# A change to a kernel

A Trainium2 kernel in raw Bass. Each change is traced through the code before it is run; then its result is given, and at the end why.

## The inputs

From the reference program:

~~~python
D_MODEL = 1024
BATCH = 1
SEQ = 256
DEPTH = 2
CTX_LEN = 256
GRID_W = 64
FN_GROUPS = 4
FN_GROUP_DIM = 128
FN_WIDTH = FN_GROUPS * FN_GROUP_DIM
DA_HEADS = 4
DA_HEAD_DIM = 64
DA_V_DIM = 2 * DA_HEAD_DIM
DA_QK_WIDTH = DA_HEADS * 2 * DA_HEAD_DIM
DA_V_WIDTH = DA_HEADS * DA_V_DIM
DA_Q_BLOCK = 128
NA_HEADS = 8
NA_HEAD_DIM = 64
NA_WIDTH = NA_HEADS * NA_HEAD_DIM
NA_ROWS = 8
NA_COLS = 16
NA_Q_BLOCK_W = 16
NA_K_BLOCK_W = 32
ROPE_THETA = 10000.0
ROPE_AXIS_DIM = DA_HEAD_DIM // 2
N_BRANCH = 3
PROJ_SPLITS = (
    FN_WIDTH,
    FN_WIDTH + DA_QK_WIDTH,
    FN_WIDTH + 2 * DA_QK_WIDTH,
    FN_WIDTH + 2 * DA_QK_WIDTH + DA_V_WIDTH,
    FN_WIDTH + 2 * DA_QK_WIDTH + DA_V_WIDTH + NA_WIDTH,
    FN_WIDTH + 2 * DA_QK_WIDTH + DA_V_WIDTH + 2 * NA_WIDTH,
    FN_WIDTH + 2 * DA_QK_WIDTH + DA_V_WIDTH + 3 * NA_WIDTH,
)
PROJ_WIDTH = PROJ_SPLITS[-1] + N_BRANCH * D_MODEL
D_FF = 2816
CONV_W = 3
N_MOD = 6
NORM_EPS = 1e-6
SUBLN_EPS = 1e-5
NEG_INF = -1e30
def setup_inputs(seed=0):
    out = dict(first_inputs(seed))
    for name, value in second_inputs(seed + 1).items():
        if name != "x":
            out[name + "_2"] = value
    return out
def setup_inputs(seed=0):
    import zlib
    import numpy as np
    out = dict(_drawn_inputs(seed))
    spreads = {}
    factors = {'g_mix': 8.0,
     'g_ffn': 5.57,
     'b_gate': 8.0,
     'lam': 3.034,
     'subln_g': 8.0,
     'rpb': 8.0,
     'conv_b': 5.706,
     'ffn1_norm_2': 4.843,
     'mix_norm_2': 3.89,
     'ffn2_norm_2': 6.025,
     'kv_norm_2': 8.0,
     'nsa_k_norm_2': 8.0,
     'cmp_pos_k_2': 8.0,
     'cmp_pos_v_2': 24.592,
     'nsa_q_norm_2': 8.0}
    for name, (base, spread) in spreads.items():
        noise = np.random.default_rng([zlib.crc32(name.encode()), seed]).standard_normal(out[name].shape)
        drawn = base * np.exp(spread * noise) if base else spread * noise
        out[name] = __import__('jax').numpy.asarray(drawn.astype(out[name].dtype))
    for name, factor in factors.items():
        out[name] = (out[name] * factor).astype(out[name].dtype)
    return out
~~~

## The kernel

This version passes the check below. Parts that the changes do not touch are left out, as marked.

~~~python
import itertools
import math
import numpy as np
import concourse.bass as bass
from concourse import mybir
from contextlib import ExitStack
F32 = mybir.dt.float32
F32R = mybir.dt.float32r
ALU = mybir.AluOpType
ACT = mybir.ActivationFunctionType
AX = mybir.AxisListType
NR = 3
NW = 4
SLAB = 2048
# ... lines 15 to 17 left out
for _l in range(2):
    _SMALL += [(f"b_ada{_l}", 48), (f"g_mix{_l}", 8), (f"g_ffn{_l}", 8), (f"b_gate{_l}", 24),
               (f"subln_g{_l}", 1), (f"conv_w{_l}", 132), (f"conv_b{_l}", 44), (f"lam{_l}", 4),
               (f"ffn1_norm{_l}", 8), (f"mix_norm{_l}", 8), (f"ffn2_norm{_l}", 8)]
_SMALL += [("g_final", 8), ("kv_norm", 8), ("k_norm", 3), ("q_norm", 1), ("pos_k", 16), ("pos_v", 16)]
SM = {}
_at = 0
for _n, _w in _SMALL:
    SM[_n] = (_at, _at + _w)
    _at += _w
# ... lines 28 to 35 stand in the diff
        out[n] = (base, base + w)
        base += w
    return out, base
# ... lines 39 to 45 stand in the diff
    def wait(self, tokens):
        for t in tokens:
            if t is None:
                continue
            if isinstance(t, list):
                self.wait(t)
                continue
            sem, value = t
            if self.seen.get(id(sem), 0) < value:
                self.seen[id(sem)] = value
                self.items.append(("wait", sem, value))
    def __call__(self, fn, *after):
        self.wait(after)
        self.items.append(("inc", fn, self.sem, 1))
        self.n += 1
        return (self.sem, self.n)
    def quiet(self, fn, *after):
        self.wait(after)
        self.items.append(("run", fn))
    def last(self):
        return (self.sem, self.n) if self.n else None
    def play(self, eng):
        for it in self.items:
# ... lines 69 to 79 left out
        self.ap, self.free = ap, []
class Slab:
    pass
def _emit(nc, mem, dram, plan):
    dry = plan is None
    plan = [] if dry else plan
    S, V, P, G, SP = (Queue(mem["sem"][n]) for n in ("act", "dve", "pe", "pool", "sp"))
    H, AH, AL, BH, BL, Y, F = (mem[n] for n in ("H", "AH", "AL", "BH", "BL", "Y", "F"))
    TMP, SQ, RS, BI, PV, CC, CX = (mem[n] for n in ("TMP", "SQ", "RS", "BI", "PV", "CC", "CX"))
    MOD, G1, G2, ST, LM, SC = (mem[n] for n in ("MOD", "G1", "G2", "ST", "LM", "SC"))
    RAWB, WH, WL, GT = mem["RAWB"], mem["WH"], mem["WL"], mem["GT"]
    act, dve, pe = nc.scalar, nc.vector, nc.tensor
    stt = dve.scalar_tensor_tensor
    def mark(name):
        MARKS.append((name, sum(x[0] != 'wait' for x in P.items)))
    def sm(name, i=0, n=None):
        a, b = SM[name]
        return PV[:, a + i:(a + i + n if n else b)]
    def cc(name):
        a, b = OC[name]
# ... lines 100 to 106 stand in the diff
    def side_load(dst, src, *after):
        sem = mem["side"][side_n[0]]
        side_n[0] += 1
        G.wait(after)
        G.items.append(("inc", lambda: nc.gpsimd.dma_start(dst, src), sem, 16))
        return (sem, 16)
    banks = [Bank(b) for b in mem["banks"]]
    bank_n = [0]
    def bank():
        while all(b.free is None for b in banks):
            tick()
        while banks[bank_n[0] % 8].free is None:
            bank_n[0] += 1
        b = banks[bank_n[0] % 8]
        bank_n[0] += 1
        b.was, b.free = b.free, None
        return b
    class Ring:
        def __init__(self, aps, free=()):
            self.t = [Bank(a) for a in aps]
            for t in self.t:
                t.free = list(free)
            self.i = 0
        def take(self):
            while all(t.free is None for t in self.t):
                assert put_off, "ring held"
                tick()
            while self.t[self.i % len(self.t)].free is None:
                self.i += 1
            b = self.t[self.i % len(self.t)]
            self.i += 1
            b.was, b.free = b.free, None
            return b
    tmps = Ring([TMP[:, i, :] for i in range(4)])
    sqs = Ring([SQ[:, i, :] for i in range(2)])
    gts = Ring([GT[:, i, :] for i in range(2)])
    loaded, slabs = {}, {}
    raw_free = [[] for _ in range(NR)]
# ... lines 145 to 147 left out
    def emit_load(j):
# ... lines 149 to 151 left out
        slot = j % NR
        dst = RAWB[:, slot, 0:kt * cols].rearrange("p (k c) -> p k c", k=kt)
        sem = mem["rawsem"][slot]
        SP.wait([raw_free[slot]])
        SP.items.append(("inc", lambda: nc.sync.dma_start(dst, src), sem, 16))
        loaded[j] = (sem, 16 * (j // NR + 1))
        s = Slab()
        s.j, s.raw, s.kt, s.cols, s.ready, s.pieces = j, dst, kt, cols, loaded[j], []
        slabs[j] = s
    def emit_split(j, i):
        s = slabs[j]
        k0, k1, c0, c1 = plan[j][3][i]
# ... lines 164 to 167 left out
        raw = s.raw[:, k0:k1, c0:c1]
        p = Slab()
        p.w, p.kt = w, k1 - k0
        p.hi = WH[:, w, 0:n].rearrange("p (k c) -> p k c", k=k1 - k0)
        p.lo = WL[:, w, 0:n].rearrange("p (k c) -> p k c", k=k1 - k0)
        t = S(lambda: act.activation(p.hi, raw, ACT.Copy), s.ready, w_free[w])
        p.ready = V(lambda: dve.tensor_tensor(p.lo, raw, p.hi.bitcast(F32), ALU.subtract), t)
# ... lines 175 to 178 left out
    def slab(src, kt, cols, cuts=()):
        j = cur[0]
        cur[0] += 1
        if dry:
            plan.append((src, kt, cols, cuts))
            emit_load(j)
        if j == 0 and not dry:
            for i in range(NR):
                emit_load(i)
        return slabs[j]
    def piece(s, i):
        while split_next[0] < len(plan):
            k, m = split_next
            if m >= len(plan[k][3]):
                split_next[:] = [k + 1, 0]
                continue
            if k not in loaded or w_busy[w_count[0] % NW]:
                break
            emit_split(k, m)
            split_next[1] = m + 1
        return s.pieces[i]
    def done(p, tok):
        w_free[p.w] = [tok]
        w_busy[p.w] = False
    def raw_done(s, tok):
        raw_free[s.j % NR] = [tok]
        emit_load(s.j + NR)
    def w_src(w, k0, kt, c0, cols):
        return w[k0 * 128:(k0 + kt) * 128, c0:c0 + cols].rearrange("(k p) c -> p k c", p=128)
    def products(out, terms, after, start=True, stop=True):
        terms = list(terms)
        n = len(terms)
        tok = None
        P.wait(after)
        for i, (a, b, *w) in enumerate(terms):
            P.wait(w)
            f = (lambda a=a, b=b, i=i: pe.matmul(out, a, b, start=start and i == 0,
                                                  stop=stop and i == n - 1))
            if i == n - 1:
                tok = P(f)
            else:
                P.quiet(f)
        return tok
    def split_terms(s, c0, xh, xl, after, k_of=lambda k: k):
# ... lines 223 to 228 left out
    def tick():
        for _ in range(len(put_off)):
            if put_off:
                put_off.pop(0)()
    def later(ticks, f):
        put_off.append(f if ticks == 1 else lambda: later(ticks - 1, f))
# ... lines 235 to 250 left out
    def gemm(w, col0, ncols, T, xh, xl, after, evac, kt=8, k0=0, width=256, fine=True):
# ... lines 252 to 266 left out
    def gemm_tok(w, col0, ncols, tiles, after, evac, A=slice(0, 512), fine=True):
        for c in range(0, ncols, 256):
            s = slab(w_src(w, 0, 8, col0 + c, 256), 8, 256, [(0, 4, 0, 256), (4, 8, 0, 256)])
            ps = [piece(s, 0), piece(s, 1)]
            for i, tt in enumerate(tiles):
                b = bank()
                def terms():
# ... lines 274 to 303 left out
        b.free = [t]
        t = V(lambda: dve.reciprocal(RS[:, 0:T], RS[:, 0:T]), t)
        return S(lambda: act.activation(RS[:, 0:T], RS[:, 0:T], ACT.Sqrt), t)
    class Norm:
        def __init__(self, T, at_once=False):
            self.T, self.b, self.n, self.square = T, None, 0, None
            if at_once:
                for k in range(8):
                    self.add(k)
        def add(self, k):
            T, q = self.T, sqs.take()
# ... lines 315 to 317 left out
        def sum(self):
            if self.square is None:
# ... lines 320 to 322 left out
            if self.b is None:
                self.b = bank()
            self.n += 1
            b = self.b
            self.t = P(lambda: pe.matmul(b.ap[:, 0:T], ones, q.ap[:, 0:T], start=i == 0, stop=i == 7),
                       ts, b.was if i == 0 else None, t_cc)
# ... lines 329 to 331 left out
        def whole(self, gain, out):
            self.sum()
            for k in range(8):
                V(_stt_norm(stt, out(k), H, RS, k, 0, self.T, gain), self.tr)
        def split(self, segs, last_use, a0=0):
            self.sum()
            ready = Each()
            for k in range(8):
                m = tmps.take()
                for c0, c1, gain, shift in segs:
                    tv = V(_stt_norm(stt, m.ap[:, c0:c1], H, RS, k, c0, c1, gain), self.tr, m.was)
                for c0, c1, gain, shift in segs:
                    bias = shift(k) if shift else 0.0
                    dh, dl = AH[:, k, a0 + c0:a0 + c1], AL[:, k, a0 + c0:a0 + c1]
                    th = S(_act_id(act, dh, m.ap[:, c0:c1], bias), tv, last_use)
                    if shift:
                        tl = V(_stt_lo(stt, dl, m.ap[:, c0:c1], bias, dh), th)
                    else:
                        tl = V(_sub(dve, dl, m.ap[:, c0:c1], dh.bitcast(F32)), th)
                m.free = [tl]
                ready.append(tl)
            return ready
    t_pv = side_load(PV[:, :], dram["small"])
    t_cc = side_load(CC[:, :], dram["consts"])
    t_x = [side_load(H[:, :, 0:256], dram["xT"]), side_load(H[:, :, 256:512], dram["ctxT"])]
# ... lines 357 to 388 stand in the diff
        def turn():
            tb = bank()
            for i in range(nk):
                f = (lambda i=i: pe.transpose(tb.ap[:, i * 128:i * 128 + 128], w.ap[:, i * 128:i * 128 + 128], ident))
                if i < nk - 1:
                    P.quiet(f, t_w, tb.was)
                else:
                    t = P(f, t_w, tb.was)
            w.free = [t]
            pt = sqs.take()
            t1 = S(lambda: act.activation(pt.ap[:, 0:nk * 128], tb.ap[:, 0:nk * 128], ACT.Copy), t, pt.was)
            tb.free = [t1]
            def out():
                o, was = out_ps()
                t2 = products(o, [(v_at(i), pt.ap[:, i * 128:i * 128 + 128]) for i in range(nk)], [t1, was])
                pt.free = [t2]
                then(t2)
            later(1, out)
        later(1, turn)
# ... lines 408 to 410 left out
    def run_units(units, first):
        for u in units:
            tick()
            first(u)
            yield
    mark("ada0")
    finish(ada(0, 0, 16))
    S.wait([t_cc, t_x])
    V.wait([t_cc, t_x])
    def layer(l, nrm):
        T = 512 if l == 0 else 256
        nq = T // 128
        w_in = dram["w_in"][l]
# ... lines 424 to 429 left out
        t_a = nrm.split([(0, 256, lambda k: G1[:, l, k, 0:1], mod(l, 0, 0)),
                         (256, 512, lambda k: G1[:, l, k, 1:2], mod(l, 0, 1))], P.last())
        lv = sm(f"lam{l}")[0:64, :].rearrange("p (a b) -> p a b", b=2)
        pp = ST[0:64, 20:22]
        t = V(lambda: dve.tensor_tensor(pp, lv[:, :, 0], lv[:, :, 1], ALU.mult))
        lb = bank()
        t = P(lambda: pe.matmul(lb.ap[:, 0:2], ones[0:64, :], pp, start=True, stop=True), t, lb.was)
        t = S(lambda: act.activation(ST[:, 22:24], lb.ap[:, 0:2], ACT.Exp), t, V.last())
        lb.free = [t]
        t_lam = V(lambda: dve.tensor_scalar(LM[:, 0:1], ST[:, 23:24], ST[:, 22:23], -lam_init,
                                            ALU.subtract, ALU.add), t)
        def merge(branch, wname, boff, t_b):
            for np_ in range(4):
                gt = []
                def ev_gate(n, ps, t, b):
                    g = gts.take()
                    bias = sm(f"b_gate{l}", branch * 8 + np_ * 2 + n, 1)
# ... lines 447 to 463 left out
        fprev = [P.last(), S.last(), V.last()]
# ... lines 465 to 470 left out
        def tok_dft(g):
            for tt in range(nq):
                b = bank()
                t = products(b.ap[:, 0:256], [(F[:, g, tt * 128:tt * 128 + 128], csm)], [t_u, t_c1, b.was])
                dst = yf[:, tt, g, :]
                b.free = [V(lambda b=b, dst=dst: dve.tensor_copy(dst, b.ap[:, 0:256]), t, fprev)]
            return V.last()
        def seq_dft(g, t_y):
            b = bank()
            for s_ in range(T // 256):
                terms = []
# ... lines 482 to 496 left out
        fprev = [P.last(), S.last(), V.last()]
        def ev_rope(dst_of, scale, n_all):
            def ev(n, ps, t, b):
                dst = dst_of(n)
                t = S(lambda: act.activation(dst[:, 0:n_all], ps, ACT.Copy, scale=scale), t, fprev)
                def rotate():
                    b = bank()
                    tp = products(b.ap[:, 0:256], [(cx(O1, "rot"), dst[:, 0:256])], [t, t_c1, b.was])
                    def add():
                        m1, m2 = tmps.take(), tmps.take()
                        V(lambda: dve.tensor_tensor(m1.ap[:, 0:256], dst[:, 0:256], cx(O1, "cos"), ALU.mult), tp, m1.was)
                        tb = V(lambda: dve.tensor_tensor(m2.ap[:, 0:256], b.ap[:, 0:256], cx(O1, "sin"), ALU.mult), m2.was)
# ... lines 509 to 529 left out
        def da1(u):
            h, qt = u
            while h // 2 not in have:
                next(filler, None)
            n0 = 0 if qt < 2 else 256
# ... lines 535 to 550 left out
        def subln(h):
            q = sqs.take()
            t = S(lambda: act.activation(q.ap[:, 0:T], q_of(h)[:, 0:T], ACT.Square), q.was, S.last())
            def sums():
# ... lines 555 to 557 left out
                def scale():
# ... lines 559 to 565 left out
        def da2(u, st):
            h, qt = u
# ... lines 568 to 590 left out
        fprev = [P.last(), S.last(), V.last()]
# ... lines 592 to 609 left out
        def load_bias(h):
            dst = BI[:, (h % 2) * 512:(h % 2) * 512 + 512]
# ... lines 612 to 614 left out
        def na1(u):
            h, qt = u
            while h // 4 not in have:
                next(filler, None)
            n0 = 0 if qt < 2 else 256
# ... lines 620 to 638 left out
        def na2(u, st):
            h, qt = u
# ... lines 641 to 706 left out
    def ffn(w_up, w_down, T, xa, xl, t_a, up, pair, res, hook):
        chunks = [list(range(c, min(c + 4, 22))) for c in range(0, 22, 4)]
        half_free = [P.last(), P.last()]
        ready = {}
        def do_up(ci):
            base = (ci % 2) * 4
            ready[ci] = Each()
            for a0 in range(0, len(chunks[ci]), 2):
                h0 = chunks[ci][a0]
                store = []
                for part in range(2):
                    s = slab(w_src(w_up, 0, 8, part * DFF + h0 * 128, 256), 8, 256, [(0, 8, 0, 128), (0, 8, 128, 256)])
                    for j in range(2):
                        p = piece(s, j)
                        b = bank()
                        ps = b.ap[:, 0:T]
                        t = products(ps, split_terms(p, 0, xa, xl, t_a), [b.was, p.ready])
                        done(p, t)
                        tick()
                        b.free = up(part * 22 + h0 + j, store)(ps, t)
                    if part == 0:
                        yield
                for j in range(2):
                    ready[ci].append(pair(base + a0 + j, store[j], store[2 + j], half_free[ci % 2]))
                yield
        def do_down(ci, hook=None):
            base = (ci % 2) * 4
            kt = len(chunks[ci])
            for c in range(2):
                s = slab(w_src(w_down, chunks[ci][0], kt, c * 512, 512), kt, 512, [(0, kt, 0, 256), (0, kt, 256, 512)])
                for j in range(4):
                    if j % 2 == 0:
                        p = piece(s, j // 2)
                    b = bank()
                    ps = b.ap[:, 0:T]
                    t = products(ps, split_terms(p, j % 2 * 128, lambda k: BH[:, base + k, 0:T],
                                                 lambda k: BL[:, base + k, 0:T], ready[ci]), [b.was, p.ready])
                    if j % 2:
                        done(p, t)
                    tick()
                    b.free = res(c * 4 + j, ps, t, b, hook)
                half_free[ci % 2] = t
                yield
        for ci in range(len(chunks)):
            yield from do_up(ci)
            if ci:
                yield from do_down(ci - 1)
        yield from do_down(len(chunks) - 1, hook)
    nrm = layer(0, Norm(512, True))
    nrm = layer(1, nrm)
# ... lines 757 to 763 stand in the diff
    xl2 = lambda k: AL[:, k, T:2 * T]
    bh = lambda k: BH[:, k, 0:T]
    bl = lambda k: BL[:, k, 0:T]
    FF = F[:, :, :].rearrange("p a b -> p (a b)")
    YY = Y[:, :, :].rearrange("p a b -> p (a b)")
    def gains(name):
        return [(0, 256, lambda k: sm(name, k, 1), None)]
    def swiglu(w1, w2, t_a, nrm):
        wide = Ring([Y[:, 5 + i // 2, (i % 2) * 256:(i % 2) * 256 + 256] for i in range(6)]
                    + [H[:, i, 256:512] for i in range(4)], [P.last(), S.last(), V.last()])
        def up(tile, store):
            def ev(ps, t):
                if tile < 22:
                    m = wide.take()
                    t = S(lambda: act.activation(m.ap, ps, ACT.Silu), t, m.was)
# ... lines 779 to 781 left out
                t = V(lambda: dve.tensor_tensor(a.ap, a.ap, ps, ALU.mult), t, ta)
# ... lines 783 to 785 left out
        def pair(dst, a, bb, free):
            m, t = bb
            t = split_to(BH[:, dst, 0:T], BL[:, dst, 0:T], m.ap, t, free)
            m.free = [t]
            return t
        def res(n, ps, t, b, hook=None):
            h = H[:, n, 0:T]
            t = V(lambda: stt(h, ps, 0.5, h, ALU.mult, ALU.add), t, V.last())
            if hook:
                hook.add(n)
            return [t]
        yield from ffn(w1, w2, T, xa, xl, t_a, up, pair, res, nrm)
    def add_res(hook):
        def ev(n, ps, t, b):
            h = H[:, n, 0:T]
            t = V(lambda: dve.tensor_tensor(h, ps, h, ALU.add), t, V.last())
            hook.add(n)
# ... lines 803 to 805 left out
    t_a = Norm(T, True).split(gains("ffn1_norm0"), P.last())
    nrm = Norm(T)
    finish(swiglu(dram["f1_in"][0], dram["f1_out"][0], t_a, nrm))
    mark("sb_proj")
    t_a = nrm.split(gains("mix_norm0"), P.last())
    fprev = [P.last(), S.last(), V.last()]
    wq = dram["sb_qkv"][0]
    def ev_sq(n0):
        def ev(n, ps, t, b):
            dst = FF[:, (n0 + n) * 256:(n0 + n) * 256 + 256]
            if n0 < 8:
                return [S(lambda: act.activation(dst, ps, ACT.Copy, scale=0.125), t, fprev)]
            return [V(lambda: dve.tensor_copy(dst, ps), t, fprev)]
        return ev
    def ev_sv(tt, c, ps, t):
        dst = FF[:, 4096 + tt * 1024 + c:4096 + tt * 1024 + c + 256]
        return [S(lambda: act.activation(dst, ps, ACT.Copy), t, fprev)]
    have = {}
    def sb_qk(j):
        yield from gemm(wq, 256 * j, 256, T, xa, xl, t_a, ev_sq(2 * j))
        yield from gemm(wq, 1024 + 256 * j, 256, T, xa, xl, t_a, ev_sq(8 + 2 * j))
        have[j] = [V.last(), S.last()]
# ... lines 828 to 837 stand in the diff
    def sb1(h):
        while h // 4 not in have:
            next(sb_fill, None)
        r = slice((h % 2) * 64, (h % 2) * 64 + 64)
        q = FF[r, (h // 2) * 256:(h // 2) * 256 + 256]
        k = FF[r, 2048 + (h // 2) * 256:2048 + (h // 2) * 256 + 256]
        b = bank()
        products(b.ap[:, 0:256], [(k[:, 0:128], q)], [b.was, have[h // 4]])
        t = products(b.ap[:, 256:384], [(k[:, 128:256], q[:, 128:256])], [])
        z = b.ap[:, 0:384]
        e, ls, L = ys.take(), ys.take(), ys.take()
        t = S(lambda: act.activation(e.ap, z, ACT.Abs), t, e.was)
        t = S(lambda: act.activation(e.ap, e.ap, ACT.Exp, scale=-1.0), t)
        t = S(lambda: act.activation(e.ap, e.ap, ACT.Ln, bias=1.0), t)
        t = V(lambda: stt(ls.ap, z, 0.0, e.ap, ALU.min, ALU.subtract), t, ls.was)
        e.free = [t]
        t = V(lambda: dve.tensor_tensor(L.ap, ls.ap, z, ALU.subtract), t, L.was)
        b.free = [t]
        t = V(lambda: dve.tensor_tensor(ends(L.ap), ends(L.ap), past2, ALU.mult), t, t_c2)
        later(2, lambda: sb2(h, (ls, L, t)))
    def sb2(h, st):
        ls, L, t = st
        b = bank()
        P.quiet(lambda: pe.matmul(b.ap[:, 0:256], tri, L.ap[:, 0:256], start=True, stop=False), t, b.was)
        P.quiet(lambda: pe.matmul(b.ap[:, 128:256], ones, L.ap[:, 256:384], start=False, stop=True))
        t = P(lambda: pe.matmul(b.ap[:, 256:384], tri, L.ap[:, 256:384], start=True, stop=True))
        L.free = [t]
        t = V(lambda: dve.tensor_tensor(ls.ap, b.ap[:, 0:384], ls.ap, ALU.add), t)
        b.free = [t]
        t = S(lambda: act.activation(ls.ap, ls.ap, ACT.Exp), t)
        t = V(lambda: dve.tensor_tensor(ends(ls.ap), ends(ls.ap), past2, ALU.mult), t)
        def out():
            if h % 2 == 0:
                sbo[h // 2] = bank()
            ob = sbo[h // 2]
            r = slice((h % 2) * 64, (h % 2) * 64 + 64)
            v = lambda tt: FF[:, 4096 + tt * 1024 + h * 64:4096 + tt * 1024 + h * 64 + 64]
            P.quiet(lambda: pe.matmul(ob.ap[r, 0:256], v(0), ls.ap[:, 0:256], start=True, stop=False), t, ob.was, t_v)
            t1 = P(lambda: pe.matmul(ob.ap[r, 128:256], v(1), ls.ap[:, 256:384], start=False, stop=True))
            ls.free = [t1]
            if h % 2:
# ... lines 879 to 885 stand in the diff
    mark("sb_out")
    nrm = Norm(T)
    finish(gemm(dram["sb_out"][0], 0, 1024, T, bh, bl, t_o, add_res(nrm)))
    mark("ffn2_0")
    t_a = nrm.split(gains("ffn2_norm0"), P.last())
    nrm = Norm(T)
    finish(swiglu(dram["f2_in"][0], dram["f2_out"][0], t_a, nrm))
    mark("kv_ffn1_1")
    t_a = nrm.split(gains("ffn1_norm1"), P.last())
    t_a2 = nrm.split(gains("kv_norm"), P.last(), a0=256)
# ... lines 896 to 900 left out
    VC = FF[0:15, 3136:3392].rearrange("p (g d) -> p g d", g=4)
    X2 = [FF[:, 4096 + i * 1024:5120 + i * 1024].rearrange("p (g t) -> p g t", g=4) for i in range(2)]
    BK = [YY[:, i * 960:i * 960 + 960] for i in range(2)]
    HID = [YY[:, 1920 + i * 120:2040 + i * 120].rearrange("p (a c) -> p a c", a=2) for i in range(2)]
    W2 = [YY[:, 2160 + i * 128:2288 + i * 128].rearrange("p (a c) -> p a c", a=2) for i in range(2)]
    fprev = [P.last(), S.last(), V.last()]
    t_w2 = [side_load(W2[i], dram[n].rearrange("(a p) c -> p a c", p=128), fprev) for i, n in enumerate(("k_w2", "v_w2"))]
    wkv = dram["w_kv"]
    hn = Ring([H[:, 4 + i, 256:512] for i in range(4)], fprev)
    def ev_x2(i):
        def ev(n, ps, t, b):
            for a in range(2):
                S(lambda a=a: act.activation(X2[i][0:64, 2 * n + a, :], ps[a * 64:a * 64 + 64, :], ACT.Copy), t, fprev)
            for a in range(2):
                V(lambda a=a: dve.tensor_copy(X2[i][64:128, 2 * n + a, 0:255], ps[a * 64:a * 64 + 64, 1:256]),
                  S.last(), fprev)
            return [S.last(), V.last()]
        return ev
    def head_norm_rope(ps, T_, gcol, cosn, sinn, rot, t_in, rows, ones_, finish_, ps_bank):
        q = sqs.take()
        t0 = S(lambda: act.activation(q.ap[0:rows, 0:T_], ps, ACT.Square), t_in, q.was)
        def sums():
            b = bank()
            t1 = products(b.ap[0:rows, 0:T_], [(ones_, q.ap[0:rows, 0:T_])], [t0, b.was])
            q.free = [t1]
            def scale():
                rs = RS[0:rows, 0:T_]
                t = V(lambda: dve.tensor_scalar(rs, b.ap[0:rows, 0:T_], 1.0 / 64, 1e-6, ALU.mult, ALU.add), t1, V.last())
# ... lines 929 to 931 left out
                m = hn.take()
# ... lines 933 to 935 left out
                def rotate():
                    b2 = bank()
                    t3 = products(b2.ap[0:rows, 0:T_], [(rot, x)], [t2, b2.was, t_c2])
                    def add():
# ... lines 940 to 965 left out
    def kv_phase():
        A2 = slice(256, 512)
        yield from gemm(wkv, 0, 256, T, xa2, xl2, t_a2, ev_x2(0), fine=False)
        yield from gemm(wkv, 256, 256, T, xa2, xl2, t_a2, ev_x2(1), fine=False)
        t_x2 = [S.last(), V.last()]
        for i, n in enumerate(("pos_k", "pos_v")):
            bk = BK[i].rearrange("p (k g n) -> p g n k", k=16, g=4)
            pos = sm(n)
            for g in range(4):
                for half in range(2):
                    src = X2[i][:, g, half * 16:half * 16 + 240].rearrange("p (n k two) -> p n k two", n=15, k=8)[:, :, :, 0]
                    add = pos[:, None, half * 8:half * 8 + 8].to_broadcast([128, 15, 8])
                    dst = bk[:, g, :, half * 8:half * 8 + 8]
                    t_bk = V(lambda src=src, add=add, dst=dst: dve.tensor_tensor(dst, src, add, ALU.add), t_x2, fprev)
            yield
        yield from gemm_tok(wkv, 768, 256, range(2), t_a2, ev_val(VS), A=A2, fine=False)
        for i, n in enumerate(("k_w1", "v_w1")):
            bs = [bank(), bank()]
            for half in range(2):
                s = slab(w_src(dram[n], half * 8, 8, 0, 256), 8, 256)
                for j in range(2):
                    terms = [(s.raw[:, k, j * 128:j * 128 + 128], BK[i][:, (half * 8 + k) * 60:(half * 8 + k) * 60 + 60])
# ... lines 988 to 994 left out
        yield from gemm(wkv, 512, 256, T, xa2, xl2, t_a2, ev_key(K2S, 1), fine=False)
# ... lines 996 to 1001 left out
        head_norm_rope(kb.ap[0:64, 0:60], 60, sm("k_norm", 0, 1)[0:64, :], cx(O2, "cosc")[0:64, :], cx(O2, "sinc")[0:64, :],
                       cx(O2, "rot2")[0:64, 0:64], t, 64, ones[0:64, 0:64], fin_kc, kb)
        vb = bank()
        for g in range(4):
            t = products(vb.ap[0:15, g * 64:g * 64 + 64], [(HID[1][:, j, g * 15:g * 15 + 15], W2[1][:, j, :]) for j in range(2)],
                         [t_hid, t_w2, vb.was])
        vb.free = [V(lambda: dve.tensor_copy(FF[0:15, 3136:3392], vb.ap[0:15, 0:256]), t, fprev)]
        yield
        yield from gemm_tok(wkv, 1280, 256, range(2), t_a2, ev_val(VW), A=A2, fine=False)
        yield from gemm(wkv, 1024, 256, T, xa2, xl2, t_a2, ev_key(K2W, 2), fine=False)
    nrm = Norm(T)
    weave(swiglu(dram["f1_in"][1], dram["f1_out"][1], t_a, nrm), kv_phase(), 34, 17)
    t_kv = [V.last(), S.last()]
    mark("ns_proj")
    t_a = nrm.split(gains("mix_norm1"), P.last())
    fprev = [P.last(), S.last(), V.last()]
    win = dram["nsa_in"][0]
    qn8 = LM[:, 2:3]
    t_q8 = V(lambda: dve.tensor_scalar(qn8, sm("q_norm"), 0.125, None, ALU.mult))
    have = {}
    def ns_q(j):
        def ev(n, ps, t, b):
            dst = FF[:, 4096 + (2 * j + n) * 256:4352 + (2 * j + n) * 256]
            def fin(x, y, t):
                return [V(lambda: dve.tensor_tensor(dst, x, y, ALU.add), t, fprev)]
            head_norm_rope(ps, 256, qn8, cx(O2, "cos2"), cx(O2, "sin2"), cx(O2, "rot2"), [t, t_q8], 128, bones, fin, b)
        yield from gemm(win, 256 * j, 256, T, xa, xl, t_a, ev)
        for _ in range(4):
            tick()
            yield
        flush()
        have[j] = [V.last(), S.last()]
    def ns_gates():
        s = piece(slab(w_src(win, 0, 8, 1024, 48), 8, 48, [(0, 8, 0, 48)]), 0)
        for tt in range(2):
            b = bank()
            tk = slice(tt * 128, tt * 128 + 128)
            terms = []
            for k in range(8):
                terms += [(AH[:, k, tk], s.hi[:, k, :], t_a[k]), (AH[:, k, tk], s.lo[:, k, :]), (AL[:, k, tk], s.hi[:, k, :])]
            t = products(b.ap[:, 0:48], terms, [b.was, s.ready])
            b.free = [S(lambda tt=tt, b=b: act.activation(YY[:, tt * 48:tt * 48 + 48], b.ap[:, 0:48], ACT.Sigmoid), t, fprev)]
        done(s, t)
    GA = YY[:, 0:96].rearrange("p (q b h) -> p q b h", q=2, b=3)
    q0 = ns_q(0)
    next(q0)
    next(q0)
# ... lines 1049 to 1057 stand in the diff
        h, qt = u
        while h // 4 not in have:
# ... lines 1060 to 1066 stand in the diff
        products(b.ap[:, 0:nk], [(q, K2S[r, g, 0:nk])], [b.was, have[g], t_kv])
        products(b.ap[:, nk:2 * nk], [(q, K2W[r, g, 0:nk])], [])
        t = products(bc.ap[:, 0:15], [(q, KC[r, g * 15:g * 15 + 15])], [bc.was])
# ... lines 1070 to 1076 stand in the diff
        S(lambda: act.activation(p.ap[:, 0:nk], sw[:, 0, :], ACT.Exp, bias=ST[:, c + 1:c + 2],
                                 accum_out=ST[:, c + 4:c + 5]), t, p.was)
        t = S(lambda: act.activation(p.ap[:, nk:2 * nk], sw[:, 1, :], ACT.Exp, bias=ST[:, c + 2:c + 3],
                                     accum_out=ST[:, c + 5:c + 6]))
        b.free = [t]
# ... lines 1082 to 1088 stand in the diff
        g = h // 4
        t = V(lambda: dve.reciprocal(ST[:, c + 3:c + 6], ST[:, c + 3:c + 6]), t)
        t = V(lambda: dve.tensor_tensor(ST[:, c + 3:c + 6], ST[:, c + 3:c + 6], GA[:, qt, :, h], ALU.mult), t, t_ga)
        V(lambda: dve.tensor_scalar(p.ap[:, 0:nk], p.ap[:, 0:nk], ST[:, c + 4:c + 5], None, ALU.mult), t)
        V(lambda: dve.tensor_scalar(p.ap[:, nk:2 * nk], p.ap[:, nk:2 * nk], ST[:, c + 5:c + 6], None, ALU.mult))
        t = V(lambda: dve.tensor_scalar(pc.ap[:, 0:15], pc.ap[:, 0:15], ST[:, c + 3:c + 4], None, ALU.mult))
        nb = nk // 64
        def turn():
            tb, tc = bank(), bank()
            for j in range(nb):
                P.quiet(lambda j=j: pe.transpose(tb.ap[:, j * 128:j * 128 + 128], p.ap[:, j * 128:j * 128 + 128], ident), t, tb.was)
# ... lines 1100 to 1106 stand in the diff
            tc.free = [tv]
            def out():
                if qt == 0 and h % 2 == 0:
                    no[h // 2] = bank()
                ob = no[h // 2]
                r = slice((h % 2) * 64, (h % 2) * 64 + 64)
                terms = [(VC[:, g, :], ptc.ap[0:15, 0:128])]
                for j in range(nb):
                    vx = VS if j < nb // 2 else VW
                    terms.append((vx[:, j % (nb // 2), g * 64:g * 64 + 64], pt.ap[:, j * 128:j * 128 + 128]))
                t = products(ob.ap[r, qt * 128:qt * 128 + 128], terms, [ta, tv, ob.was])
                pt.free = ptc.free = [t]
                if qt == 1 and h % 2 == 1:
# ... lines 1120 to 1126 stand in the diff
    weave(run_units([(h, qt) for h in range(16) for qt in range(2)], ns1), ns_fill, 32, 24)
    mark("ns_out")
    nrm = Norm(T)
    finish(gemm(dram["nsa_out"][0], 0, 1024, T, bh, bl, t_o, add_res(nrm)))
    mark("ffn2_1")
    t_a = nrm.split(gains("ffn2_norm1"), P.last())
    finish(swiglu(dram["f2_in"][1], dram["f2_out"][1], t_a, None))
    mark("end")
    SP.wait([V.last()])
    SP.items.append(("inc", lambda: nc.sync.dma_start(dram["out"], H[:, :, 0:256]), mem["outsem"], 16))
    SP.wait([(mem["outsem"], 16)])
    return plan, dict(sync=SP, scalar=S, vector=V, tensor=P, gpsimd=G), side_n[0]
def _stt_norm(stt, dst, H, RS, k, c0, c1, gain):
    return lambda: stt(dst, H[:, k, c0:c1], gain(k), RS[:, c0:c1], ALU.mult, ALU.mult)
def _act_id(act, dst, src, bias):
    if isinstance(bias, float):
        return lambda: act.activation(dst, src, ACT.Copy)
# ... lines 1144 to 1149 stand in the diff
            ("w_up", "w_up"), ("w_down", "w_down"), ("f1_in", "ffn1_w_in_2"), ("f1_out", "ffn1_w_out_2"),
            ("f2_in", "ffn2_w_in_2"), ("f2_out", "ffn2_w_out_2"), ("sb_qkv", "sb_w_qkv_2"), ("sb_out", "sb_w_out_2"),
            ("w_kv", "nsa_w_kv_2"), ("k_w1", "cmp_k_w1_2"), ("k_w2", "cmp_k_w2_2"), ("v_w1", "cmp_v_w1_2"),
            ("v_w2", "cmp_v_w2_2"), ("nsa_in", "nsa_w_in_2"), ("nsa_out", "nsa_w_out_2")]
NSIDE = 30
def build(nc, dram):
    ctx = ExitStack()
    with ctx:
        def sb(name, shape, dt=F32):
            return ctx.enter_context(nc.sbuf_tensor(name, shape, dt))
        def sem(name):
            return ctx.enter_context(nc.semaphore(name))
        mem = dict(H=sb("H", [128, 8, 512]), AH=sb("AH", [128, 8, 512], F32R), AL=sb("AL", [128, 8, 512], F32R),
# ... lines 1163 to 1171 stand in the diff
        mem["rawsem"] = [sem(f"s_raw{i}") for i in range(NR)]
        mem["side"] = [sem(f"s_side{i}") for i in range(NSIDE)]
        mem["outsem"] = sem("s_out")
        plan, _, _ = _emit(nc, mem, dram, None)
        _, queues, _ = _emit(nc, mem, dram, plan)
        block = ctx.enter_context(nc.Block())
        @block.sync
# ... lines 1179 to 1192 left out
def _constants():
# ... lines 1194 to 1197 left out
    consts = np.concatenate([eye, np.ones((128, 128)), bones], 1)
    i = np.arange(128)
    a = 2 * np.pi * np.outer(i, i) / 128
    cs = np.concatenate([np.cos(a), np.sin(a)], 1)
    j = np.arange(256)
    a = 2 * np.pi * (np.outer(j, j) % 256) / 256
    c256 = np.concatenate([np.cos(a), -np.sin(a)], 1) / np.sqrt(256 * 128)
    c256 = c256.reshape(2, 128, 512).transpose(1, 0, 2).reshape(128, 1024)
# ... lines 1206 to 1217 left out
    c1 = np.concatenate([cs, rot, cos, sin], 1)
    rot2 = np.zeros((128, 128))
    for base in (0, 64):
        for m in range(8):
            rot2[base + m + 8, base + m] = -1
            rot2[base + m, base + m + 8] = 1
# ... lines 1224 to 1231 left out
                s[base + m] = np.sin(ang)[:, m % 8]
        return c, s
    c2, s2 = tables(t)
    cc_, sc_ = tables(np.tile(np.arange(15) * 16 + 31, 4))
    causal = np.where(i[None, :] <= i[:, None], 0.0, -1e30)
    tri = (i[:, None] > i[None, :]).astype(f)
    past = (i[:, None] < i[None, :]).astype(f)
# ... lines 1239 to 1247 stand in the diff
        return v.reshape(-1, 128).T
    parts = {"c": col(a["c"]), "c_ctx": col(a["c_ctx"])}
    for l in range(2):
        for n in ("b_ada", "g_mix", "g_ffn", "b_gate", "subln_g", "conv_w", "conv_b"):
            parts[f"{n}{l}"] = col(a[n][l])
        parts[f"lam{l}"] = np.concatenate([a["lam"][l].T, np.zeros((64, 4), np.float32)], 0)
        for n in ("ffn1_norm", "mix_norm", "ffn2_norm"):
# ... lines 1255 to 1257 left out
    parts["k_norm"] = np.concatenate([a["nsa_k_norm_2"].T] * 2, 0)
    parts["q_norm"] = np.concatenate([a["nsa_q_norm_2"].T] * 2, 0)
    parts["pos_k"] = col(a["cmp_pos_k_2"])
    parts["pos_v"] = col(a["cmp_pos_v_2"])
    out = {"small": np.ascontiguousarray(np.concatenate([parts[n] for n, _ in _SMALL], 1))}
# ... lines 1263 to 1275 left out
def kernel(**inputs):
# ... lines 1277 to 1281 left out
    arrays, dram = {}, {}
    for name, v in host.items():
        arrays[f"in_{name}"] = v
        dram[name] = nc.dram_tensor(f"in_{name}", v.shape, F32, kind="ExternalInput").ap()
    dram["out"] = nc.dram_tensor("out_0", (128, 8, 256), F32, kind="ExternalOutput").ap()
    build(nc, dram)
# ... lines 1288 to 1290 left out
~~~

## The check

Each version is built for the chip and then run in the instruction-level simulator with its race detector on. The run must end, and the outputs must be finite and agree with the reference within bounds. A version can fail by a data race, a semaphore race, a deadlock, NaN or inf, wrong values, a read of memory that it has not written, or a refusal by the build. The simulator fills memory that was never written with NaN and refuses most reads of bytes that still belong to an earlier tile. The race detector takes semaphore waits and drains, with what follows from them, as order. Queue order serves between TensorE's matmuls and transposes, except in the row-tile case below; on another engine it does not order a compute instruction's write after an earlier compute instruction's read, whatever the distance. It also counts as data races, when nothing orders them, two engines on one PSUM bank and 32-partition quadrant, reads included; two matmuls from different row tiles of one tiling mode into one bank and quadrant; and two Pool instructions in which different Q7 cores both read or both write the same 16 partitions, the cores being counted from each operand's start partition. A wait on an engine's compute instruction covers its earlier compute instructions. Most reads of SBUF or PSUM bytes last written under another tensor's name are refused, padding included.

## Change 1, to the kernel above

~~~diff
--- before.py
+++ after.py
@@ -28,8 +28,8 @@
 NSM = _at
 _CC = [("ident", 128), ("ones", 128), ("bones", 128)]
 _C1 = [("cs128", 256), ("rot", 128), ("cos", 256), ("sin", 256)]
-_C2 = [("cos2", 256), ("sin2", 256), ("rot2", 128), ("cosc", 60), ("sinc", 60), ("causal", 128),
-       ("tri", 128), ("past", 128), ("cmask", 30), ("anyv", 1)]
+_C2 = [("cos2", 256), ("sin2", 256), ("rot2", 128), ("cosc", 60), ("sinc", 60)]
+_C3 = [("causal", 128), ("tri", 128), ("past", 128), ("cmask", 30), ("anyv", 1)]
 def _offsets(items, base=0):
     out = {}
     for n, w in items:
@@ -39,7 +39,7 @@
 OC, NCC = _offsets(_CC)
 O1, NC1 = _offsets(_C1)
 O2, NC2 = _offsets(_C2)
-NCX = max(NC1, NC2)
+O3, NC3 = _offsets(_C3)
 class Queue:
     def __init__(self, sem):
         self.sem, self.items, self.n, self.seen = sem, [], 0, {}
@@ -100,7 +100,7 @@
         return CC[:, a:b]
     def cx(table, name):
         a, b = table[name]
-        return CX[:, a:b]
+        return (BI if table is O2 else CX)[:, a:b]
     put_off = []
     ident, ones, bones = cc("ident"), cc("ones"), cc("bones")
     side_n = [0]
@@ -357,32 +357,55 @@
     t_c1 = side_load(CX[:, 0:NC1], dram["consts1"])
     S.wait([t_pv])
     V.wait([t_pv])
-    sc_v = SC[:, :].rearrange("p (k s) -> p k s", s=2)
+    t_z = V(lambda: dve.memset(SC[:, :].bitcast(F32), 0.0))
+    sc_f = ST[:, 0:16].rearrange("p (s k) -> p s k", s=2)
+    sc_v = SC[:, :].rearrange("p (k c) -> p k c", k=8)
     for i, n in enumerate(("c", "c_ctx")):
-        t_sc = S(lambda i=i, n=n: act.activation(sc_v[:, :, i], sm(n), ACT.Silu))
+        t_sc = S(lambda i=i, n=n: act.activation(sc_f[:, i, :], sm(n), ACT.Silu))
+    for i in range(2):
+        t_sc = S(lambda i=i: act.activation(sc_v[:, :, i], sc_f[:, i, :], ACT.Copy), t_sc, t_z)
+    for i in range(2):
+        t_sv = V(lambda i=i: dve.tensor_tensor(sc_v[:, :, 2 + i], sc_f[:, i, :], sc_v[:, :, i].bitcast(F32), ALU.subtract), t_sc)
     def ada(l, n0, n1):
-        b = bank()
-        t = None
-        for c in range(n0, n1, 2):
-            s = slab(w_src(dram["w_ada"][l], 0, 8, c * 128, 256), 8, 256)
-            for j in range(2):
-                o = b.ap[:, 2 * (c - n0 + j):2 * (c - n0 + j) + 2]
-                t = products(o, [(s.raw[:, k, j * 128:j * 128 + 128], sc_v[:, k, :]) for k in range(8)],
-                             [s.ready, t_sc, b.was])
-            raw_done(s, t)
-            if c + 2 < n1:
-                yield
-        n = n1 - n0
-        bias = sm(f"b_ada{l}", n0, n)[:, :, None].to_broadcast([128, n, 2])
-        t = V(lambda: dve.tensor_tensor(MOD[:, l, n0:n1, :], b.ap[:, 0:2 * n].rearrange("p (n s) -> p n s", s=2),
-                                        bias, ALU.add), t)
-        b.free = [t]
-        for want, dst, g in ((8, G1, "g_mix"), (32, G2, "g_ffn")):
-            if n0 <= want < n1:
-                for s_ in range(2):
-                    V(lambda want=want, dst=dst, g=g, s_=s_: stt(dst[:, l, :, s_], MOD[:, l, want:want + 8, s_], 1.0,
-                                                                 sm(f"{g}{l}"), ALU.add, ALU.mult), t)
-        yield
+        for c in range(n0, n1, 4):
+            b = bank()
+            for half in range(2):
+                s = slab(w_src(dram["w_ada"][l], 0, 8, (c + 2 * half) * 128, 256), 8, 256, [(0, 4, 0, 256), (4, 8, 0, 256)])
+                for i in range(2):
+                    p = piece(s, i)
+                    terms = []
+                    for k in range(4):
+                        terms += [(sc_v[:, 4 * i + k, :], p.hi[:, k, :]), (sc_v[:, 4 * i + k, :], p.lo[:, k, :])]
+                    t = products(b.ap[0:4, half * 256:half * 256 + 256], terms, [p.ready, t_sc, t_sv, b.was],
+                                 start=i == 0, stop=i == 1)
+                    done(p, t)
+                tick()
+                if half == 0:
+                    yield
+            rows = sqs.take()
+            t = S(lambda rows=rows, b=b: act.activation(rows.ap[0:4, :], b.ap[0:4, :], ACT.Copy), t, rows.was)
+            b.free = [t]
+            ada_out(l, c, rows, t)
+            yield
+    def ada_out(l, c, rows, t0):
+        def turn():
+            b = bank()
+            for j in range(4):
+                f = (lambda j=j: pe.transpose(b.ap[:, 4 * j:4 * j + 4], rows.ap[0:4, j * 128:j * 128 + 128], ident[0:4, 0:4]))
+                t = P(f, t0, b.was, t_cc)
+            rows.free = [t]
+            bias = sm(f"b_ada{l}", c, 4)[:, :, None].to_broadcast([128, 4, 2])
+            o = b.ap[:, 0:16].rearrange("p (n s) -> p n s", s=4)
+            m = MOD[:, l, c:c + 4, :]
+            t = V(lambda: dve.tensor_tensor(m, o[:, :, 0:2], bias, ALU.add), t)
+            t = V(lambda: dve.tensor_tensor(m, m, o[:, :, 2:4], ALU.add), t)
+            b.free = [t]
+            for first, dst, g in ((8, G1, "g_mix"), (32, G2, "g_ffn")):
+                if first <= c < first + 8:
+                    for s_ in range(2):
+                        V(_gain(stt, dst[:, l, c - first:c - first + 4, s_], MOD[:, l, c:c + 4, s_],
+                                sm(f"{g}{l}", c - first, 4)), t)
+        later(1, turn)
     def mod(l, part, s_):
         return lambda k: MOD[:, l, part * 8 + k, s_:s_ + 1]
     def attend_pv(w, nk, v_at, out_ps, t_w, then):
@@ -757,7 +780,8 @@
     mark("fnorm")
     nrm.whole(lambda k: sm("g_final", k, 1), lambda k: H[:, k, 0:256])
     T = 256
-    t_c2 = side_load(CX[:, 0:NC2], dram["consts2"], P.last(), V.last())
+    t_c2 = [side_load(BI[:, 0:NC2], dram["consts2"], P.last(), V.last()),
+            side_load(CX[:, 0:NC3], dram["consts3"], P.last(), V.last())]
     xa = lambda k: AH[:, k, 0:T]
     xl = lambda k: AL[:, k, 0:T]
     xa2 = lambda k: AH[:, k, T:2 * T]
@@ -828,10 +852,10 @@
     finish(sb_qk(0))
     finish(gemm_tok(wq, 2048, 1024, range(2), t_a, ev_sv))
     t_v = S.last()
-    tri, past = cx(O2, "tri"), cx(O2, "past")
+    tri, past = cx(O3, "tri"), cx(O3, "past")
     sbo = {}
     t_o = Each([None] * 8)
-    ys = Ring([YY[:, i * 512:i * 512 + 384] for i in range(8)], fprev)
+    ys = Ring([YY[:, i * 512:i * 512 + 384] for i in range(8)] + [TMP[:, i, 0:384] for i in range(4)], fprev)
     def ends(ap):
         return ap[:, 0:384].rearrange("p (a b) -> p a b", a=3)[:, 0:3:2, :]
     past2 = past[:, None, :].to_broadcast([128, 2, 128])
@@ -879,7 +903,7 @@
                 i = h // 2
                 t_o[i] = split_to(BH[:, i, 0:T], BL[:, i, 0:T], ob.ap[:, 0:T], t1)
                 ob.free = [t_o[i]]
-        later(1, out)
+        later(2, out)
     mark("sb_att")
     sb_fill = itertools.chain(sb_qk(1), sb_qk(2), sb_qk(3))
     weave(run_units(range(16), sb1), sb_fill, 16, 13)
@@ -1049,9 +1073,10 @@
     next(q0)
     ns_gates()
     finish(q0)
-    t_ga = V(lambda: dve.tensor_scalar(GA[:, 0, 0, :], GA[:, 0, 0, :], cx(O2, "anyv"), None, ALU.mult), S.last())
-    caus = cx(O2, "causal")[:, None, :].to_broadcast([128, 2, 128])
-    pcs = Ring([YY[:, 512 + i * 128:640 + i * 128] for i in range(4)], fprev)
+    t_ga = V(lambda: dve.tensor_scalar(GA[:, 0, 0, :], GA[:, 0, 0, :], cx(O3, "anyv"), None, ALU.mult), S.last())
+    caus = cx(O3, "causal")[:, None, :].to_broadcast([128, 2, 128])
+    pcs = Ring([YY[:, 512 + i * 128:640 + i * 128] for i in range(8)], fprev)
+    pts = Ring([Y[:, i, :] for i in range(3, 8)], fprev)
     no = {}
     t_o = Each([None] * 8)
     def ns1(u):
@@ -1060,7 +1085,7 @@
             next(ns_fill, None)
         g = h // 4
         r = slice((h % 2) * 64, (h % 2) * 64 + 64)
-        i = (2 * h + qt) % 2
+        i = (2 * h + qt) % 4
         nk = 128 * (qt + 1)
         q = FF[r, 4096 + (h // 2) * 256 + qt * 128:4096 + (h // 2) * 256 + qt * 128 + 128]
         b, bc = bank(), bank()
@@ -1070,7 +1095,7 @@
         sw = b.ap[:, 0:2 * nk].rearrange("p (a c) -> p a c", a=2)
         c = 8 * i
         ta = V(lambda: dve.tensor_tensor(sw[:, :, nk - 128:nk], sw[:, :, nk - 128:nk], caus, ALU.add), t)
-        tb = V(lambda: dve.tensor_tensor(bc.ap[:, 0:15], bc.ap[:, 0:15], cx(O2, "cmask")[:, qt * 15:qt * 15 + 15], ALU.add), t)
+        tb = V(lambda: dve.tensor_tensor(bc.ap[:, 0:15], bc.ap[:, 0:15], cx(O3, "cmask")[:, qt * 15:qt * 15 + 15], ALU.add), t)
         t = V(lambda: dve.tensor_reduce(ST[:, c + 1:c + 3], sw, AX.X, ALU.max, negate=True), ta, S.last())
         t = V(lambda: dve.tensor_reduce(ST[:, c:c + 1], bc.ap[:, 0:15], AX.X, ALU.max, negate=True), tb)
         p, pc = tmps.take(), pcs.take()
@@ -1082,7 +1107,7 @@
         t = S(lambda: act.activation(pc.ap[:, 0:15], bc.ap[:, 0:15], ACT.Exp, bias=ST[:, c:c + 1],
                                      accum_out=ST[:, c + 3:c + 4]), pc.was)
         bc.free = [t]
-        later(1, lambda: ns2(u, (nk, c, p, pc, t)))
+        later(2, lambda: ns2(u, (nk, c, p, pc, t)))
     def ns2(u, st):
         h, qt = u
         nk, c, p, pc, t = st
@@ -1100,7 +1125,7 @@
             t1 = P(lambda: pe.transpose(tc.ap[0:15, 0:128], pc.ap[:, 0:15], ident), tc.was)
             p.free = [t1]
             pc.free = [t1]
-            pt, ptc = sqs.take(), pcs.take()
+            pt, ptc = pts.take(), pcs.take()
             ta = S(lambda: act.activation(pt.ap[:, 0:nb * 128], tb.ap[:, 0:nb * 128], ACT.Copy), t1, pt.was)
             tb.free = [ta]
             tv = V(lambda: dve.tensor_copy(ptc.ap[0:15, :], tc.ap[0:15, 0:128]), t1, ptc.was)
@@ -1120,7 +1145,7 @@
                     i = h // 2
                     t_o[i] = split_to(BH[:, i, 0:T], BL[:, i, 0:T], ob.ap[:, 0:T], t)
                     ob.free = [t_o[i]]
-            later(1, out)
+            later(2, out)
         later(1, turn)
     mark("ns_att")
     ns_fill = itertools.chain(ns_q(1), ns_q(2), ns_q(3))
@@ -1144,6 +1169,8 @@
     return lambda: act.activation(dst, src, ACT.Identity, bias=bias)
 def _stt_lo(stt, dst, src, bias, hi):
     return lambda: stt(dst, src, bias, hi.bitcast(F32), ALU.add, ALU.subtract)
+def _gain(stt, dst, scale, g):
+    return lambda: stt(dst, scale, 1.0, g, ALU.add, ALU.mult)
 def _sub(dve, dst, a, b):
     return lambda: dve.tensor_tensor(dst, a, b, ALU.subtract)
 _WEIGHTS = [("w_ada", "w_ada"), ("w_in", "w_in"), ("w_a", "w_a"), ("w_b", "w_b"), ("w_c", "w_c"), ("w_out", "w_out"),
@@ -1163,9 +1190,9 @@
                    BH=sb("BH", [128, 8, 512], F32R), BL=sb("BL", [128, 8, 512], F32R), Y=sb("Y", [128, 8, 512]),
                    F=sb("F", [128, 12, 512]), TMP=sb("TMP", [128, 4, 512]), SQ=sb("SQ", [128, 2, 512]), GT=sb("GT", [128, 2, 512]),
                    RS=sb("RS", [128, 512]), BI=sb("BI", [128, 1024]), PV=sb("PV", [128, NSM]),
-                   CC=sb("CC", [128, NCC]), CX=sb("CX", [128, NCX]), MOD=sb("MOD", [128, 2, 48, 2]),
-                   G1=sb("G1", [128, 2, 8, 2]), G2=sb("G2", [128, 2, 8, 2]), ST=sb("ST", [128, 24]),
-                   LM=sb("LM", [128, 4]), SC=sb("SC", [128, 16]), RAWB=sb("RAWB", [128, NR, SLAB]),
+                   CC=sb("CC", [128, NCC]), CX=sb("CX", [128, NC1]), MOD=sb("MOD", [128, 2, 48, 2]),
+                   G1=sb("G1", [128, 2, 8, 2]), G2=sb("G2", [128, 2, 8, 2]), ST=sb("ST", [128, 32]),
+                   LM=sb("LM", [128, 4]), SC=sb("SC", [128, 32], F32R), RAWB=sb("RAWB", [128, NR, SLAB]),
                    WH=sb("WH", [128, NW, PIECE], F32R), WL=sb("WL", [128, NW, PIECE], F32R))
         mem["banks"] = [ctx.enter_context(nc.psum_tensor(f"PS{i}", [128, 512], F32)) for i in range(8)]
         mem["sem"] = {n: sem("s_" + n) for n in ("act", "dve", "pe", "pool", "sp")}
@@ -1239,9 +1266,10 @@
     cend = np.arange(15) * 16 + 31
     cmask = np.concatenate([np.where(cend[None, :] <= (i + q * 128)[:, None], 0.0, -1e30) for q in range(2)], 1)
     anyv = (i >= 31).astype(f)[:, None]
-    k2 = np.concatenate([c2, s2, rot2, cc_, sc_, causal, tri, past, cmask, anyv], 1)
+    k2 = np.concatenate([c2, s2, rot2, cc_, sc_], 1)
+    k3 = np.concatenate([causal, tri, past, cmask, anyv], 1)
     return {n: np.ascontiguousarray(v.astype(f)) for n, v in
-            dict(consts=consts, consts1=c1, c256=c256, consts2=k2).items()}
+            dict(consts=consts, consts1=c1, c256=c256, consts2=k2, consts3=k3).items()}
 def _layout(inp):
     a = {n: np.asarray(v) for n, v in inp.items()}
     def col(v):
~~~

### Trace

1. Hunks in order.
 - Tables: `_C2` keeps 760 columns; `_C3` takes causal, tri, past, cmask, anyv (415). `cx` reads `BI` for O2 and `CX` otherwise.
 - `SC` becomes F32R, 8x4; silu goes to `ST[:, 0:16]`.
 - `ada` now uses split pieces, a bank per four chunks, an `sqs` row tile and a delayed `ada_out`.
 - `t_c2` becomes a list of two side loads.
 - `ys` grows to 12, four of them `TMP`; the sb `out` is delayed by 2.
 - ns: `pcs` 8, new `pts` 5 in `Y`, `ST` slots 4, delays of 2.
 - `_gain`, new sizes, `consts3`.

2. Sizes. O2 is 256+256+128+60+60 = 760, within `BI` at 1024. O3 is 3*128+30+1 = 415, and NC1 is 256+128+256+256 = 896, so `CX` at 896 holds both. `k2` and `k3` concatenate in the same order as their offset tables. `CX` shrinks by 279 columns while `ST` and `SC` grow by 8 and 16, so space falls.

3. Does the load into `BI` overwrite a neighbourhood bias still being read? Both loads wait `P.last(), V.last()`, taken after both layers and after `nrm.whole`. The readers of `BI` are in left-out lines; a V or P reader is covered, and an S reader whose result V or P consumed is covered too. The chain of the final norm runs P, V, S, V, so earlier S work lies behind `V.last()`.

4. Do all users of the tables wait for both loads? `wait` recurses on lists, so `t_c2` as a list works. In sb1, V waits `t_c2` before `past2`. The `tri` matmul waits that V token `t`. `rot` in head_norm_rope waits `t_c2` on P. The ns uses of `caus`, `cmask` and `anyv` sit on V after its wait. One extra side semaphore is used. The printed loads are 5 at the start, 2 here, 2 for `W2`; the bias loads and the c256 load are left out, and eight heads in two layers would give 16 more plus a few. That looks to stay within 30, but cannot be fully counted.

5. `SC`. V memsets it, and S writes columns 0:2 of each group after `t_z`. V then writes columns 2:4 after `t_sc`, whose chain includes `t_z`, so the V write after the V memset is ordered through S. In the first loop `t_sc` ends as the second Silu token, which covers the first. Every one of the 32 columns is written before P reads with `t_sc, t_sv`, and both writers round to F32R.

6. `ada` arithmetic. The stationary operand is [128, 4] (hi_c, hi_ctx, lo_c, lo_ctx); the moving one is `p.hi` or `p.lo`, [128, 256]. The output is `b.ap[0:4, 0:256]`, then 256:512. The first piece has start at its first term, the second piece none, so eight k blocks accumulate. Does half 1's start harm half 0? The Trainium skill's PSUM page says `first_mm` clears written-bits over the bank and quadrant, not data; half 0's group is already finished, so its sums stand. Adding columns 2:4 to 0:2 after the transpose gives (hi+lo)*(hi+lo).

7. `ada_out`. `rows.ap[0:4, 128j..]` transposed with `ident[0:4, 0:4]` gives [128, 4] at column 4j; j = 0..3 fills 0:16. All four come from one row tile, so they need no extra order. V adds the bias with one PSUM input, then adds `o[:, :, 2:4]` after `t`. The bank is released on the second add. `rows.free` is the last transpose. The lambdas close over per-call names, and `f` binds `j`; the S copy binds `rows` and `b`. For gains, c = 8 and 12 fill G1 slices 0:4 and 4:8; c = 32 and 36 do G2. Call ranges other than 0..16 are in left-out lines.

8. Is `MOD` emitted before its first use? `finish(ada(0, 0, 16))` leaves the last `turn` queued if `finish` does not flush; `finish` is left out. With a Norm following, `split` calls `self.sum()` and then takes gains. `ada` itself ticks after each half, so all but the chunk 12 turn are surely out. Without a flush, G1's 4:8 would need another tick before `split` reads them. But the later-based `attend_pv` and gemm evacuations already need draining at the end of a generator, and `flush` exists, so this remains an unseen but probable closure.

9. Ring `sqs` has two slots, and `rows` holds one until `turn`. With `pt` or a Norm square holding the other, `take` ticks while `put_off` holds that same `turn`, which frees `rows`. A held row always has its turn queued, so it cannot by itself trip "ring held".

10. Weight pieces. The cuts (0,4) and (4,8) of 256 columns give 1024 elements, the form `gemm_tok` already uses; `done` releases each. `raw_done` is gone with its direct load; the split's hidden tail must reissue loads, as it does for gemm slabs with the same cuts.

11. `ST` 0:16 as `sc_f`: later V writes to these columns must follow V's own reads. `t_sv` is waited by P, and later V work waits P tokens, so the order exists.

12. `ys` with `TMP`. The initial free is `fprev`, after `mix_norm0`'s split, so old TMP readers are covered. The reverse: ffn2's split takes `tmps` with stale `m.was`. Could V overwrite a tile P still reads? V also waits `self.tr`, reached through Norm's P matmuls, which come after all sb matmuls on P, and then V and S. All three engines' sb accesses are behind it. Occupancy at sb1(h): L of h-1, ls of h-1..h-3, and three new: 7 of 12.

13. `out` delayed by 2: one FIFO with equal hops keeps h = 0, 1, 2... in order, so `sbo[h // 2]` exists before its odd head. The final heads need the drain at the end of `weave`, which is left out; later(1) chains needed it already.

14. ns slots. i = 0..3 gives c = 0..24, last used column 29 of 32. Unit u+4 reuses c; ns2(u) ran two ticks after u. S's `accum_out` waits `t` from a later V reduce, which covers ns2(u)'s V reads. V's reduce waits `S.last()`, covering the bias reads.

15. `pcs` spans YY 512:1536, `pts` YY 1536:4096, GA 0:96: disjoint. Earlier tenants (BK, HID, W2, `wide`) lie before the `fprev` that both rings carry, P's reads of HID and W2 included. Per tick, pc is held by three units and ptc by at most three, 7 at the peak of 8; pts at most 3 of 5; tmps 3 of 4. Banks in ns1 and turn are released inside the call, with one `ob` held as before.

16. Weighing. No printed line shows a fault. The riskiest new access is `TMP` shared by `ys` and `tmps` with separate free lists; the wait on `self.tr` in `split` closes it. What remains open is the hidden draining in `finish` and `weave`, and the side-semaphore count. The forecast is a pass.

Verdict before the run: it passes the check (chance of passing: 80 in 100).

### Result

The version passed the check.

## Why change 1 passed

A near version read memory that it had not written, or went out of bounds:

~~~text
RuntimeError: Attempt to read data for psum tensor PS5 (id: 6) accessed memory that's uninitialized
~~~

From that version to this one:

~~~diff
--- before.py
+++ after.py
@@ -384,5 +384,5 @@
                     yield
             rows = sqs.take()
-            t = S(lambda: act.activation(rows.ap[0:4, :], b.ap[0:4, :], ACT.Copy), t, rows.was)
+            t = S(lambda rows=rows, b=b: act.activation(rows.ap[0:4, :], b.ap[0:4, :], ACT.Copy), t, rows.was)
             b.free = [t]
             ada_out(l, c, rows, t)
~~~

The easiest place to break was the copy out of PSUM in `ada`. `S(...)` only stores the lambda; `play` calls it after emission, when the loop `for c in range(n0, n1, 4)` has ended. A lambda that closed over `rows` and `b` would then see the last chunk's values on every trip. The defaults `lambda rows=rows, b=b:` freeze each chunk's own tile and bank. This rule comes from the code and Python's closures.

The near version lacked those defaults, and the lines that differ are exactly these. From the printed lines, for `finish(ada(0, 0, 16))`: chunk 0 takes PS0, chunk 4 PS1, and the tick in its first half runs the turn on PS2. Chunk 8 takes PS3, its tick PS4, and chunk 12 takes PS5. So chunk 0's copy would read PS5 after waiting only for the matmuls into PS0. The message names PS5 as uninitialized; that first copy is the likely reader.

`ada_out` receives `rows` as a parameter, and `turn` has its own `b`, so its lambdas need no defaults except `j=j`. `products` already binds `a`, `b` and `i`.

On a chip. No chip run of this version is shown, and a pass in the simulator leaves that open.

The trace in hindsight. The forecast was right. Step 7 touched the deciding line ("the S copy binds `rows` and `b`") but did not say what would happen without it; step 16 named the `TMP` sharing as the riskiest access instead.

Step 15 is false: "7 at the peak of 8" contradicts its own counts, three plus three, which is 6. Step 9 is false: "A held row always has its turn queued"; `tick` pops `turn` before it runs, and `turn` calls `bank()` while the row is still held.

Steps 3, 4, 8, 10 and 13 leaned on left-out lines. The pass settles, in the simulator, the drains and the side-semaphore count.

To carry over. When a queued lambda is created inside a loop and called after emission, check that every name the loop rebinds is frozen as a default argument or belongs to a per-call scope.
